# A change to a kernel

A Trainium2 kernel in raw Bass. Each change is traced through the code before it is run; then its result is given, and at the end why.

## The inputs

From the reference program:

~~~python
D_MODEL = 1024
BATCH = 1
SEQ = 256
DEPTH = 2
DEC_BATCH = 8
DEC_SEQ = 8
PAST_LEN = 2048
PAGE_SIZE = 128
N_META = 16
MIX_WIDTH = D_MODEL
POOL_WIDTH = MIX_WIDTH // 2
CONV_WIDTH = MIX_WIDTH - POOL_WIDTH
POOL_WINDOWS = (2, 4, 8, 16)
N_POOL_GROUPS = len(POOL_WINDOWS)
POOL_GROUP = POOL_WIDTH // N_POOL_GROUPS
POOL_BUF = max(POOL_WINDOWS) - 1
CONV_KERNEL = 31
CONV_BUF = CONV_KERNEL - 1
IN_COLS = POOL_WIDTH + 2 * CONV_WIDTH
D_FF = ((8 * D_MODEL // 3 + 255) // 256) * 256
N_EXPERTS = 8
TOP_K = 2
EXPERT_FF = 7 * D_MODEL // 2
N_DENSE = (DEPTH + 1) // 2
N_MOE = DEPTH // 2
RMS_EPS = 1e-6
LN_EPS = 1e-5
kernel_name = 'hybrid_pool_conformer_conv_decoder_step'
_drawn_inputs = setup_inputs
def setup_inputs(seed: int = 0) -> dict:
    key = jax.random.key(seed)
    ks = jax.random.split(key, 24)
    f32 = jnp.float32
    def nrm(k, shape, scale):
        return jax.random.normal(k, shape, f32) * scale
    return {
        'x_prompt': nrm(ks[0], (BATCH, SEQ, D_MODEL), 1.0),
        'x_sample': nrm(ks[1], (DEC_BATCH, DEC_SEQ, D_MODEL), 1.0),
        'state_pool': nrm(ks[2], (DEPTH, DEC_BATCH, POOL_BUF, POOL_WIDTH), 1.0),
        'state_conv': nrm(ks[3], (DEPTH, DEC_BATCH, CONV_BUF, CONV_WIDTH), 0.5),
        'meta_tokens': nrm(ks[4], (N_META, D_MODEL), 1.0),
        'norm1_g': 1.0 + nrm(ks[5], (DEPTH, D_MODEL), 0.02),
        'w_in': nrm(ks[6], (DEPTH, D_MODEL, IN_COLS), D_MODEL ** -0.5),
        'pool_w': nrm(ks[7], (DEPTH, N_POOL_GROUPS, POOL_GROUP, POOL_GROUP), POOL_GROUP ** -0.5),
        'pool_scale': 1.0 + nrm(ks[8], (DEPTH, POOL_WIDTH), 0.02),
        'conv_dw_w': nrm(ks[9], (DEPTH, CONV_KERNEL, CONV_WIDTH), CONV_KERNEL ** -0.5),
        'conv_dw_b': nrm(ks[10], (DEPTH, CONV_WIDTH), 0.02),
        'conv_ln_g': 1.0 + nrm(ks[11], (DEPTH, CONV_WIDTH), 0.02),
        'conv_ln_b': nrm(ks[12], (DEPTH, CONV_WIDTH), 0.02),
        'conv_pw_w': nrm(ks[13], (DEPTH, CONV_WIDTH, CONV_WIDTH), CONV_WIDTH ** -0.5),
        'w_out': nrm(ks[14], (DEPTH, MIX_WIDTH, D_MODEL), MIX_WIDTH ** -0.5),
        'norm2_g': 1.0 + nrm(ks[15], (DEPTH, D_MODEL), 0.02),
        'ffn_w_gate': nrm(ks[16], (N_DENSE, D_MODEL, D_FF), D_MODEL ** -0.5),
        'ffn_w_up': nrm(ks[17], (N_DENSE, D_MODEL, D_FF), D_MODEL ** -0.5),
        'ffn_w_down': nrm(ks[18], (N_DENSE, D_FF, D_MODEL), D_FF ** -0.5),
        'router_w': nrm(ks[19], (N_MOE, D_MODEL, N_EXPERTS), D_MODEL ** -0.5),
        'moe_w_gate': nrm(ks[20], (N_MOE, N_EXPERTS, D_MODEL, EXPERT_FF), D_MODEL ** -0.5),
        'moe_w_up': nrm(ks[21], (N_MOE, N_EXPERTS, D_MODEL, EXPERT_FF), D_MODEL ** -0.5),
        'moe_w_down': nrm(ks[22], (N_MOE, N_EXPERTS, EXPERT_FF, D_MODEL), EXPERT_FF ** -0.5),
        'final_norm_g': 1.0 + nrm(ks[23], (D_MODEL,), 0.02),
    }
def setup_inputs(seed=0):
    import zlib
    import numpy as np
    out = dict(_drawn_inputs(seed))
    spreads = {}
    factors = {}
    for name, (base, spread) in spreads.items():
        noise = np.random.default_rng([zlib.crc32(name.encode()), seed]).standard_normal(out[name].shape)
        drawn = base * np.exp(spread * noise) if base else spread * noise
        out[name] = jnp.asarray(drawn.astype(out[name].dtype))
    for name, factor in factors.items():
        out[name] = (out[name] * factor).astype(out[name].dtype)
    return out
~~~

## The kernel

This version passes the check below. Parts that the changes do not touch are left out, as marked.

~~~python
from contextlib import ExitStack
import concourse.bass as bass
from concourse import mybir
F32 = mybir.dt.float32
F32R = mybir.dt.float32r
I32 = mybir.dt.int32
# ... lines 7 to 12 stand in the diff
RAW = 6
SPLIT = 3
SLOT = 2048
RSQRT_SEED = float(0x5F3759DF)
def hybrid_trunk(nc, x_prompt, x_sample, state_pool, state_conv, meta_tokens, norm1_g, w_in, pool_w,
# ... lines 18 to 20 left out
    D = x_prompt.shape[2]
    SEQ, META = x_prompt.shape[1], meta_tokens.shape[0]
    DB, DS = x_sample.shape[0], x_sample.shape[1]
# ... lines 24 to 29 left out
    NE = router_w.shape[2]
    EF = moe_w_gate.shape[3]
    KD = D // P
    TP = META + SEQ
    T = TP + DB * DS
    TT = T // 3
# ... lines 36 to 40 left out
    PSEG, CSEG = PB + TP, CB + TP
    PS1, CS1 = PB + DS, CB + DS
    PEXT, CEXT = PSEG + DB * PS1, CSEG + DB * CS1
    HB = DB // 2
    WIN_ORDER = [2, 4, 3, 5, 1, 0]
    POOL_ORDER = (2, 3, 0, 1)
# ... lines 47 to 53 left out
    S_POOL_W, S_PW, S_OUT = S_LATE + 1, S_LATE + 2, S_LATE + 3
    MIX_SLOTS = 12 + N_DIAG
    DOWN_PARTS = [[6, 6, 5, 5], [6, 6, 5, 5], [8, 8, 6], [8, 8, 6]]
    FFN_BASE = MIX_SLOTS
    N_GU = 2 * (FF // 256)
    DOWN_BASE = FFN_BASE + N_GU
    MIX_BASE = [0, DOWN_BASE + sum(len(x) for x in DOWN_PARTS)]
    MOE_BASE = MIX_BASE[1] + MIX_SLOTS
# ... lines 62 to 74 stand in the diff
        for name in names:
            GROUP[name] = len(GROUP)
    plan(*[("x", k) for k in range(KD)], ("params",))
    for l in range(L):
# ... lines 79 to 88 left out
        plan(*[("state", l, i) for i in range(5)])
        if l == 0:
# ... lines 91 to 96 stand in the diff
        def sb(name, shape, dt=F32, at=ctx):
            return at.enter_context(nc.sbuf_tensor(name, shape, dt))
        raw = sb("raw", [P, RAW, SLOT])
        w_hi = sb("w_hi", [P, SPLIT, SLOT], F32R)
        w_lo = sb("w_lo", [P, SPLIT, SLOT], F32R)
        h = sb("h", [P, KD, T])
# ... lines 103 to 109 stand in the diff
        params = sb("params", [P, 64 + L * KC * TAPS])
        rw = sb("rw", [P, KD, NE])
        rwg = sb("rwg", [P, KD, NE])
        nt = sb("nt", [P, 3, 4])
# ... lines 114 to 153 left out
        moe = ctx
# ... lines 155 to 200 stand in the diff
        mm_done, evac = sem("mm_done"), sem("evac")
        consts = sem("consts")
        x_landed, par_landed, past_landed = sem("x_landed"), sem("par_landed"), sem("past_landed")
        x_hi_done, x_lo_done = sem("x_hi_done"), sem("x_lo_done")
        sq_ready, sums_done, sums_read = sem("sq_ready"), sem("sums_done"), sem("sums_read")
        ext_zero = sem("ext_zero")
        z_scaled, tanh_done, v_done = sem("z_scaled"), sem("tanh_done"), sem("v_done")
        pooled, pooled_hi, pooled_lo = sem("pooled"), sem("pooled_hi"), sem("pooled_lo")
# ... lines 209 to 212 left out
        diag_hi_done, diag_lo_done, factors_done = sem("diag_hi_done"), sem("diag_lo_done"), sem("factors_done")
        ln_centred, ln_sq = sem("ln_centred"), sem("ln_sq")
        ln_scaled, ln_act, ln_lo = sem("ln_scaled"), sem("ln_act"), sem("ln_lo")
        sq_pair, sq_sum = sem("sq_pair"), sem("sq_sum")
        packed = sem("packed")
        rw_landed, conv_step = sem("rw_landed"), sem("conv_step")
        gate_scaled, silu_done = sem("gate_scaled"), sem("silu_done")
        f_ready, f_hi_done, f_lo_done = sem("f_ready"), sem("f_hi_done"), sem("f_lo_done")
# ... lines 221 to 235 stand in the diff
            return GROUP[[("x", k), ("wout", 0, k), ("down", k)][i]] + 1
# ... lines 237 to 373 left out
        def split_hi_pass(act, p, i):
            n = MOE_BASE + i
            r, hi, _ = parts(n)
# ... lines 377 to 379 left out
        def split_lo_pass(dve, p, i):
            r, hi, lo = parts(MOE_BASE + i)
# ... lines 382 to 385 left out
        def _(sp):
            def reuse(n):
                sp.wait_ge(lo_done, n - RAW + 1)
            for t, r, m, name, row in PIECES:
                sp.dma_start(x_tok[r:r + m, t, :], SRC[name][row:row + m, :]).then_inc(x_landed, 16)
            for n, (src, nk, ncol) in enumerate(SLOTS):
                if is_diag(n):
                    continue
                if n >= RAW:
# ... lines 395 to 400 stand in the diff
                    todo += [(up_slot(j) + i, moe_w_up, i, j) for i in (0, 1)]
                    for jj in ([j - 1] if j else []) + ([j] if j == NJ - 1 else []):
                        todo += [(down_slot(jj) + i, moe_w_down, i, jj) for i in (0, 1)]
                    for i, w, half, jj in todo:
# ... lines 405 to 407 left out
                        if w is moe_w_down:
                            src = we[:, (4 * jj + 2 * half) * P:(4 * jj + 2 * half + 2) * P, :]
                            src = src.rearrange("a (k p) n -> p (a k) n", p=P)
                            dst = raw_slot(n).rearrange("p (k n) -> p k n", k=2)
                        else:
                            src = we[:, 4 * half * P:4 * (half + 1) * P, 512 * jj:512 * (jj + 1)]
# ... lines 414 to 419 stand in the diff
            n_over = sp.value_load(eids[0:1, 6:7], min_val=0, max_val=5)
            with sp.If(n_over > 0):
                with sp.Fori(0, n_over) as i:
# ... lines 423 to 428 stand in the diff
                    sp.wait_ge(fin_out, t + 1)
                    sp.dma_start(DST[name][row:row + m, :], yt[r:r + m, t, :]).then_inc(stored, 16)
                    n_out += 1
            sp.wait_ge(stored, 16 * n_out)
            sp.wait_ge(state_stored, 16 * 5 * L)
        @block.gpsimd
        def _(pool):
            step = [0]
            def link(ins):
                step[0] += 1
                ins.then_inc(pool_step, 1)
                pool.wait_ge(pool_step, step[0])
            link(nc.gpsimd.memset(ident[:], 0.0))
            link(nc.gpsimd.affine_select(out=ident[:], in_=ident[:], compare_op=ALU.not_equal, fill=1.0,
                                         base=0, pattern=[[-1, P]], channel_multiplier=1))
            link(nc.gpsimd.memset(ones[:], 1.0))
# ... lines 445 to 452 stand in the diff
                link(nc.gpsimd.memset(inv_cnt[:, t:t + 1], 1.0 / (t + 1)))
            nc.gpsimd.sem_inc(consts, 1)
# ... lines 455 to 477 left out
            def mixer_layer(l):
# ... lines 479 to 538 left out
                for i, (dst, rows) in enumerate(state_dsts(l)):
                    pool.wait_ge(evac, GROUP[("state", l, i)] + 1)
                    pool.dma_start(dst, state_io[0:rows, i, :]).then_inc(state_stored, 16)
# ... lines 542 to 544 left out
            def fold(x, out):
                n = 2 * NE
                while n > 2:
# ... lines 548 to 553 stand in the diff
            link(nc.gpsimd.tensor_tensor(n_chunks[:], over[:, 0, :], over[:, 1, :], ALU.add))
            link(nc.gpsimd.memset(key[:, 0, 0:1], 0.0))
            for e in range(1, NE):
                link(nc.gpsimd.tensor_tensor(key[:, 0, e:e + 1], key[:, 0, e - 1:e], n_chunks[:, e - 1:e], ALU.add))
            link(nc.gpsimd.tensor_copy(key_sum[:], key[:, 0, NE - 1:NE]))
            link(nc.gpsimd.tensor_scalar(key[:, 1, :], key[:, 0, :], 2.0, None, ALU.add))
            link(nc.gpsimd.tensor_scalar(key[:, 0, :], key[:, 0, :], 1.0, None, ALU.add))
            link(nc.gpsimd.tensor_tensor(key[:], key[:], over[:], ALU.mult))
            flat = key[:].rearrange("p c e -> p (c e)")
            for i in range(6):
# ... lines 564 to 584 stand in the diff
                while at[0] <= min(n, MOE_BASE - 1):
# ... lines 586 to 593 left out
        def split_hi_gu(act, i, s):
            r, hi, _ = parts(FFN_BASE + s)
# ... lines 596 to 598 left out
        def split_lo_gu(dve, i, s):
            r, hi, lo = parts(FFN_BASE + s)
# ... lines 601 to 603 left out
        def _(act):
# ... lines 605 to 712 left out
            for i, (_, rows) in enumerate(state_dsts(1)):
                q = GROUP[("state", 1, i)]
                act.wait_ge(mm_done, q + 1)
                nc.scalar.activation(state_io[0:rows, i, :], ps[0:rows, q % MM_BANKS, :], ACT.Copy).then_inc(evac, 1)
# ... lines 717 to 723 stand in the diff
                act.wait_ge(gather_done, p * 2 + 2)
# ... lines 725 to 737 stand in the diff
                        c = p * NJ + j
                        if i == gate_slot(j) + 1:
# ... lines 740 to 751 stand in the diff
                    if i == 0:
# ... lines 753 to 757 left out
            act.wait_ge(extra_done, 1)
            n_over = act.value_load(eids[0:1, 6:7], min_val=0, max_val=5)
            with act.If(n_over > 0):
                with act.Fori(0, n_over) as i:
# ... lines 762 to 770 stand in the diff
            step = [0]
            def link(ins):
                step[0] += 1
                ins.then_inc(dve_step, 1)
                dve.wait_ge(dve_step, step[0])
# ... lines 776 to 1044 left out
            def over_experts(ap):
                return ap.unsqueeze(2).broadcast_to([TT, 3, NE])
# ... lines 1047 to 1059 left out
            nc.vector.tensor_tensor(gt[:, :, 0], top[:, :, 1], top[:, :, 0], ALU.subtract).then_inc(gap_done, 1)
            for t in range(3):
# ... lines 1062 to 1127 stand in the diff
                dve.wait_ge(t_done, c + 1)
                nc.vector.tensor_tensor(act_f[:], act_s[:], U_, ALU.mult).then_inc(e_f, 1)
            def expert_pass(p):
# ... lines 1131 to 1159 stand in the diff
                    else:
                        after(i - 2)
            with dve.Fori(0, NE) as p:
                expert_pass(p)
            n_over = dve.value_load(eids[0:1, 6:7], min_val=0, max_val=5)
            with dve.If(n_over > 0):
                with dve.Fori(0, n_over) as i:
# ... lines 1167 to 1174 stand in the diff
                nc.vector.scalar_tensor_tensor(yt[:, t, :], yt[:, t, :], nt[0:TT, t, 1:2], gb[:, 1, :], ALU.mult, ALU.mult
                                               ).then_inc(fin_out, 1)
        @block.tensor
        def _(pe):
# ... lines 1179 to 1185 left out
            def mm3(out, a_hi, a_lo, b_hi, b_lo, start, stop):
                nc.tensor.matmul(out, a_hi, b_hi, start=start, stop=False)
                nc.tensor.matmul(out, a_hi, b_lo, start=False, stop=False)
                return nc.tensor.matmul(out, a_lo, b_hi, start=False, stop=stop)
            def dense_slot(n, ncol):
                size = slot_size(n)
                _, hi, lo = parts(n, size)
# ... lines 1193 to 1383 left out
            for c, ks in enumerate(DOWN_PARTS):
                outs = [group(("down", 2 * c + i)) for i in (0, 1)]
                k0 = 0
                for part, nk in enumerate(ks):
                    split_ready(n)
                    hi, lo = dense_slot(n, 256)
                    pe.wait_ge(f_lo_done, min(k0 + nk, NFT))
                    for i in (0, 1):
                        for k in range(nk):
                            cols = slice(P * i, P * (i + 1))
# ... lines 1394 to 1402 left out
            pe.wait_ge(hot_done, 1)
            for t in range(3):
                for u in range(t + 1):
                    nc.tensor.matmul(ps[0:TT, 7, NE * t:NE * (t + 1)], (before if u == t else ones)[0:TT, 0:TT],
                                     hot[:, u, :], start=(u == 0), stop=(u == t))
            for u in range(3):
# ... lines 1409 to 1433 stand in the diff
                        pe.wait_ge(lo_done, p * ES + (MOE_BASE + i + 1))
                        _, hi, lo = (x.rearrange("p (k n) -> p k n", k=4) for x in parts(MOE_BASE + i))
                        for k in range(4):
# ... lines 1437 to 1446 stand in the diff
                        _, hi, lo = (x.rearrange("p (k n) -> p k n", k=2) for x in parts(MOE_BASE + i))
                        for k in range(2):
# ... lines 1449 to 1457 stand in the diff
                    pe.wait_ge(e_silu, c + 1)
                    hidden(j, gate_slot(j), G_, g_done)
                    pe.wait_ge(e_f, c + 1)
# ... lines 1461 to 1486 stand in the diff
                expert_pass(p)
            pe.wait_ge(extra_done, 1)
            n_over = pe.value_load(eids[0:1, 6:7], min_val=0, max_val=5)
            with pe.If(n_over > 0):
# ... lines 1491 to 1497 stand in the diff
def kernel(**inputs):
# ... lines 1499 to 1518 left out
~~~

## The check

Each version is built for the chip and then run in the instruction-level simulator with its race detector on. The run must end, and the outputs must be finite and agree with the reference within bounds. A version can fail by a data race, a semaphore race, a deadlock, NaN or inf, wrong values, a read of memory that it has not written, or a refusal by the build. The simulator fills memory that was never written with NaN and refuses most reads of bytes that still belong to an earlier tile. The race detector takes semaphore waits and drains, with what follows from them, as order. Queue order serves between TensorE's matmuls and transposes, except in the row-tile case below; on another engine it does not order a compute instruction's write after an earlier compute instruction's read, whatever the distance. It also counts as data races, when nothing orders them, two engines on one PSUM bank and 32-partition quadrant, reads included; two matmuls from different row tiles of one tiling mode into one bank and quadrant; and two Pool instructions in which different Q7 cores both read or both write the same 16 partitions, the cores being counted from each operand's start partition. A wait on an engine's compute instruction covers its earlier compute instructions. Most reads of SBUF or PSUM bytes last written under another tensor's name are refused, padding included.

## Change 1, to the kernel above

~~~diff
--- before.py
+++ after.py
@@ -7,6 +7,7 @@
 U32 = mybir.dt.uint32
 ALU = mybir.AluOpType
 ACT = mybir.ActivationFunctionType
+AX = mybir.AxisListType
 ds = bass.ds
 P = 128
 MM_BANKS = 6
@@ -62,13 +63,15 @@
     NJ = EF // 512
     ES = 6 * NJ
     assert ES % RAW == 0
-    NSEL = NE + 6
+    CHUNKS = NE + 6
     def gate_slot(j):
         return 0 if j == 0 else 6 * j - 2
     def up_slot(j):
         return gate_slot(j) + 2
     def down_slot(j):
         return 6 * j + 8 if j < NJ - 1 else 6 * j + 4
+    def turn_slot(j):
+        return gate_slot(1) if j == 0 else down_slot(j - 1)
     HALF_DONE = (5, KD - 1)
     GROUP = {}
     def plan(*names):
@@ -91,6 +94,10 @@
             plan(*[("gu", u, i) for u in range(FF // 256) for i in range(4)])
             plan(*[("down", m) for m in range(KD)])
     N_GROUPS = len(GROUP)
+    xg = nc.dram_tensor("xg", (CHUNKS * P, D), F32, kind="Internal").ap()
+    obuf = nc.dram_tensor("obuf", ((CHUNKS + 1) * P, D), F32, kind="Internal").ap()
+    xg_chunks = xg.rearrange("(c p) d -> c p d", p=P)
+    obuf_chunks = obuf.rearrange("(c p) d -> c p d", p=P)
     with ExitStack() as ctx:
         def sem(name):
             return ctx.enter_context(nc.semaphore(name))
@@ -103,7 +110,8 @@
         ident = sb("ident", [P, P])
         ones = sb("ones", [P, P])
         before = sb("before", [P, P])
-        iota_slot = sb("iota_slot", [P, P])
+        earlier_e = sb("earlier_e", [P, NE, NE])
+        extra_base = sb("extra_base", [P, NE])
         iota_e = sb("iota_e", [P, NE])
         inv_cnt = sb("inv_cnt", [P, 16])
         state_io = sb("state_io", [DB * PB, 5, 512])
@@ -155,46 +163,48 @@
         gb = sb("gb", [TT, 2, D], F32, moe)
         yt = sb("yt", [TT, 3, D], F32, moe)
         hn = sb("hn", [TT, 3, D], F32, moe)
-        hn_hi = sb("hn_hi", [TT, 3, D], F32R, moe)
-        hn_lo = sb("hn_lo", [TT, 3, D], F32R, moe)
+        og = sb("og", [TT, 2, 3, D], F32, moe)
         xg_hi = sb("xg_hi", [P, KD, P], F32R, moe)
         xg_lo = sb("xg_lo", [P, KD, P], F32R, moe)
         act_s = sb("act_s", [P, 512], F32, moe)
         act_f = sb("act_f", [P, 512], F32, moe)
-        ft_hi = sb("ft_hi", [P, 4, P], F32R, moe)
-        ft_lo = sb("ft_lo", [P, 4, P], F32R, moe)
-        o_hi = sb("o_hi", [P, D], F32R, moe)
-        o_lo = sb("o_lo", [P, D], F32R, moe)
-        sel = sb("sel", [TT, 3, P], F32R, moe)
-        sel_t = sb("sel_t", [P, T], F32R, moe)
-        slot_gate = sb("slot_gate", [P, 1], F32, moe)
+        ft_hi = sb("ft_hi", [P, 2, 4, P], F32R, moe)
+        ft_lo = sb("ft_lo", [P, 2, 4, P], F32R, moe)
+        o = sb("o", [P, D], F32, moe)
+        xs = sb("xs", [P, D], F32, moe)
         lg = sb("lg", [TT, 3, NE], F32, moe)
         top = sb("top", [TT, 3, 8], F32, moe)
         top_i = sb("top_i", [TT, 3, 8], U32, moe)
         top_f = sb("top_f", [TT, 3, 2], F32, moe)
         gt = sb("gt", [TT, 3, 4], F32, moe)
-        hot1 = sb("hot1", [TT, 3, NE], F32, moe)
-        hot2 = sb("hot2", [TT, 3, NE], F32, moe)
+        hot2 = sb("hot2", [TT, 3, 2, NE], F32, moe)
         hot = sb("hot", [TT, 3, NE], F32, moe)
-        gates = sb("gates", [TT, 3, 2, NE], F32, moe)
-        posm = sb("posm", [TT, 3, NE], F32, moe)
-        posc = sb("posc", [TT, 3, 2, NE], F32, moe)
-        POS = sb("POS", [TT, 3, NSEL], F32, moe)
-        GT = sb("GT", [TT, 3, NSEL], F32, moe)
+        prod = sb("prod", [TT, 3, 2, NE], F32, moe)
+        rank = sb("rank", [TT, 3, 2], F32, moe)
+        jump = sb("jump", [TT, 3, 2], F32, moe)
+        row = sb("row", [TT, 3, 2], F32, moe)
+        row_i = sb("row_i", [TT, 3, 2], I32, moe)
+        lower = sb("lower", [TT, 2, 3], F32, moe)
+        part_gate = sb("part_gate", [TT, 2, 3], F32, moe)
+        out_row = sb("out_row", [TT, 2, 3], F32, moe)
+        out_row_i = sb("out_row_i", [TT, 2, 3], I32, moe)
+        out_gate = sb("out_gate", [TT, 2, 3], F32, moe)
         cnt = sb("cnt", [P, NE], F32, moe)
+        extra = sb("extra", [P, NE], F32, moe)
+        before_e = sb("before_e", [P, NE, NE], F32, moe)
+        key_e = sb("key_e", [P, NE], F32, moe)
         over = sb("over", [P, 2, NE], F32, moe)
         n_chunks = sb("n_chunks", [P, NE], F32, moe)
         key = sb("key", [P, 2, NE], F32, moe)
         pick = sb("pick", [P, 6, 2 * NE], F32, moe)
-        prod = sb("prod", [P, 6, 2 * NE], F32, moe)
+        pick_e = sb("pick_e", [P, 6, 2 * NE], F32, moe)
         key_sum = sb("key_sum", [P, 1], F32, moe)
-        prod3 = sb("prod3", [TT, 3, 2 * NE], F32, moe)
         eids_f = sb("eids_f", [P, 8], F32, moe)
         table_load = sb("table_load", [1, 1], F32, moe)
         eids = sb("eids", [P, 8], I32, moe)
         ps = ctx.enter_context(nc.psum_tensor("ps", [P, 8, 512], F32))
         SUM_BANK, TOKEN_SUMS = ps[:, 6, 0:T], ps[0:TT, 7, 0:3]
-        G_, U_, T_, X0, X1, X2 = (ps[:, i, :] for i in (0, 1, 2, 5, 6, 7))
+        G_, U_, T_, X0, X1 = (ps[:, i, :] for i in (0, 1, 2, 5, 6))
         D_ = ps[:, 3:5, :]
         landed = [sem(f"landed{i}") for i in range(RAW)]
         hi_done, lo_done, w_used = sem("hi_done"), sem("lo_done"), sem("w_used")
@@ -221,15 +231,20 @@
         state_stored = sem("state_stored")
         gb_landed, hn_sq = sem("gb_landed"), sem("hn_sq")
         rwg_done, logits_done, hot_done, ranks_done = sem("rwg_done"), sem("logits_done"), sem("hot_done"), sem("ranks_done")
-        gap_done, exp_done, hn_done, hn_hi_done, hn_lo_done = (sem(n) for n in ("gap_done", "exp_done", "hn_done", "hn_hi_done", "hn_lo_done"))
+        gap_done, exp_done, hn_done, hn_scaled = (sem(n) for n in ("gap_done", "exp_done", "hn_done", "hn_scaled"))
         tok_rstd = sem("tok_rstd")
         routed, extra_done = sem("routed"), sem("extra_done")
         top_done, route_step = sem("top_done"), sem("route_step")
-        sel_ready, gather_done, xg_hi_done, xg_lo_done = (sem(n) for n in ("sel_ready", "gather_done", "xg_hi_done", "xg_lo_done"))
+        filled, rows_done, x_sent, x_first, x_in = (
+            sem(n) for n in ("filled", "rows_done", "x_sent", "x_first", "x_in"))
+        gather_done, xg_hi_done, xg_lo_done = (sem(n) for n in ("gather_done", "xg_hi_done", "xg_lo_done"))
         g_done, u_done, e_silu, e_f, t_done, ft_hi_done, ft_lo_done, d_done = (
             sem(n) for n in ("g_done", "u_done", "e_silu", "e_f", "t_done", "ft_hi_done", "ft_lo_done", "d_done"))
-        o_hi_done, o_lo_done, comb_done, comb_read = (sem(n) for n in ("o_hi_done", "o_lo_done", "comb_done", "comb_read"))
-        selt_done, selt_read = sem("selt_done"), sem("selt_read")
+        o_done, o_stored, o_early = sem("o_done"), sem("o_stored"), sem("o_early")
+        o_last = [sem(f"o_last{i}") for i in (0, 1)]
+        o_last_stored, og_early = sem("o_last_stored"), sem("og_early")
+        og_late = [sem(f"og_late{t}") for t in range(3)]
+        out_rows_done, y_added = sem("out_rows_done"), sem("y_added")
         fin_sq, fin_out, stored = sem("fin_sq"), sem("fin_out"), sem("stored")
         dve_step, act_step, pool_step = sem("dve_step"), sem("act_step"), sem("pool_step")
         def h_group(i, k):
@@ -395,6 +410,11 @@
                     reuse(n)
                 dst = raw[:, n % RAW, 0:nk * ncol].rearrange("p (k n) -> p k n", k=nk)
                 sp.dma_start(dst, src).then_inc(landed[n % RAW], 16)
+                if FFN_BASE + RAW <= n <= FFN_BASE + RAW + CHUNKS:
+                    c = n - FFN_BASE - RAW
+                    for dst in ([xg_chunks[c]] if c < CHUNKS else []) + [obuf_chunks[c]]:
+                        sp.dma_start(dst.rearrange("p (k n) -> p k n", k=KD),
+                                     ones[:].unsqueeze(1).broadcast_to([P, KD, P])).then_inc(filled, 16)
             def load_expert(p, e):
                 for j in range(NJ):
                     todo = [(gate_slot(j) + i, moe_w_gate, i, j) for i in (0, 1)]
@@ -414,6 +434,15 @@
                             src = src.rearrange("a (k p) n -> p (a k) n", p=P)
                             dst = raw_slot(n).rearrange("p (k n) -> p k n", k=4)
                         sp.dma_start(dst, src).then_inc(landed[n % RAW], 16)
+                        if i == gate_slot(2):
+                            sp.wait_ge(gather_done, p * 2 + 2)
+                            sp.dma_start(xs[:], xg_chunks[ds(p + 1, 1)].rearrange("a p d -> p (a d)")
+                                         ).then_inc(x_in, 16)
+                        if i == gate_slot(3):
+                            sp.wait_ge(o_done, p * 2 + 2)
+                            sp.dma_start(obuf_chunks[ds(p, 1)].rearrange("a p d -> p (a d)"), o[:]
+                                         ).then_inc(o_stored, 16)
+            sp.wait_ge(filled, 16 * (2 * CHUNKS + 1))
             with sp.Fori(0, NE) as p:
                 load_expert(p, p)
             sp.wait_ge(extra_done, 1)
@@ -423,6 +452,14 @@
                     e = sp.value_load(eids[0:1, ds(i, 1)], min_val=0, max_val=NE - 1)
                     load_expert(i + NE, e)
                 sp.nop()
+            n_pass = n_over + NE
+            sp.wait_ge(o_stored, n_pass * 16 + 16)
+            sp.sem_inc(o_early, 1)
+            last_chunk = obuf_chunks[ds(n_pass, 1)].rearrange("a p d -> p (a d)")
+            for i in (0, 1):
+                sp.wait_ge(o_last[i], 1)
+                sp.dma_start(last_chunk[:, 512 * i:512 * (i + 1)], o[:, 512 * i:512 * (i + 1)]
+                             ).then_inc(o_last_stored, 16)
             n_out = 0
             for t, r, m, name, row in PIECES:
                 if name != "meta":
@@ -445,8 +482,11 @@
             link(nc.gpsimd.memset(before[:], 0.0))
             link(nc.gpsimd.affine_select(out=before[:], in_=before[:], compare_op=ALU.is_ge, fill=1.0,
                                          base=0, pattern=[[-1, P]], channel_multiplier=1))
-            link(nc.gpsimd.iota(iota_slot[:], pattern=[[1, P]], base=0, channel_multiplier=0,
+            link(nc.gpsimd.iota(extra_base[:], pattern=[[-P, NE]], base=P * (NE - 1), channel_multiplier=0,
                                 allow_small_or_imprecise_dtypes=True))
+            link(nc.gpsimd.memset(earlier_e[:], 1.0))
+            link(nc.gpsimd.affine_select(out=earlier_e[:], in_=earlier_e[:], compare_op=ALU.is_ge, fill=0.0,
+                                         base=-1, pattern=[[1, NE], [-1, NE]], channel_multiplier=0))
             link(nc.gpsimd.iota(iota_e[:], pattern=[[1, NE]], base=0, channel_multiplier=0,
                                 allow_small_or_imprecise_dtypes=True))
             for t in range(16):
@@ -548,6 +588,16 @@
                     n //= 2
                     link(nc.gpsimd.tensor_tensor(x[:, :, 0:n], x[:, :, 0:n], x[:, :, n:2 * n], ALU.add))
                 link(nc.gpsimd.tensor_tensor(out, x[:, :, 0], x[:, :, 1], ALU.add))
+            pool.wait_ge(filled, 16 * (2 * CHUNKS + 1))
+            pool.wait_ge(hn_scaled, 3)
+            pool.wait_ge(rows_done, 1)
+            for t in range(3):
+                for k in (0, 1):
+                    nc.gpsimd.indirect_dma_start(
+                        out=xg, out_offset=bass.IndirectOffsetOnAxis(ap=row_i[:, t, k:k + 1], axis=0),
+                        in_=hn[:, t, :], in_offset=None).then_inc(x_sent, 16)
+            pool.wait_ge(x_sent, 16 * 6)
+            pool.dma_start(xs[:], xg_chunks[0]).then_inc(x_first, 16)
             pool.wait_ge(routed, 1)
             for c in (0, 1):
                 link(nc.gpsimd.tensor_scalar(over[:, c, :], cnt[:], float(P * (c + 1)), None, ALU.is_gt))
@@ -564,21 +614,23 @@
                 link(nc.gpsimd.tensor_scalar(pick[:, i, :], flat, float(i + 1), None, ALU.is_equal))
             for i in range(6):
                 for c in (0, 1):
-                    link(nc.gpsimd.tensor_tensor(prod[:, i, NE * c:NE * (c + 1)], pick[:, i, NE * c:NE * (c + 1)],
+                    link(nc.gpsimd.tensor_tensor(pick_e[:, i, NE * c:NE * (c + 1)], pick[:, i, NE * c:NE * (c + 1)],
                                                  iota_e[:], ALU.mult))
-            fold(prod, eids_f[:, 0:6])
+            fold(pick_e, eids_f[:, 0:6])
             link(nc.gpsimd.tensor_tensor(eids_f[:, 6:7], key_sum[:], n_chunks[:, NE - 1:NE], ALU.add))
             link(nc.gpsimd.tensor_copy(eids[:, 0:7], eids_f[:, 0:7]))
-            for c in (0, 1):
-                link(nc.gpsimd.tensor_scalar(posc[:, :, c, :], posm[:], 1.0 - P * (c + 1), None, ALU.add))
-            for i in range(6):
-                for src, dst in ((posc, POS), (gates, GT)):
-                    for t in range(3):
-                        link(nc.gpsimd.tensor_tensor(prod3[:, t, :], src[:, t].rearrange("p c e -> p (c e)"),
-                                                     pick[0:TT, i, :], ALU.mult))
-                    fold(prod3, dst[:, :, NE + i])
-            link(nc.gpsimd.tensor_scalar(POS[:, :, NE:NSEL], POS[:, :, NE:NSEL], -1.0, None, ALU.add))
             pool.sem_inc(extra_done, 1)
+            def gather_outputs(i, t, done):
+                nc.gpsimd.indirect_dma_start(
+                    out=og[:, i, t, :], out_offset=None, in_=obuf,
+                    in_offset=bass.IndirectOffsetOnAxis(ap=out_row_i[:, i, t:t + 1], axis=0)).then_inc(done, 16)
+            pool.wait_ge(out_rows_done, 1)
+            pool.wait_ge(o_early, 1)
+            for t in range(3):
+                gather_outputs(0, t, og_early)
+            pool.wait_ge(o_last_stored, 32)
+            for t in range(3):
+                gather_outputs(1, t, og_late[t])
         def splitter(eng, split):
             at = [0]
             def to(n):
@@ -717,7 +769,7 @@
             act.wait_ge(tok_rstd, 1)
             for t in range(3):
                 act.wait_ge(hn_done, t + 1)
-                nc.scalar.activation(hn_hi[:, t, :], hn[:, t, :], ACT.Copy, scale=nt[0:TT, t, 1:2]).then_inc(hn_hi_done, 1)
+                nc.scalar.activation(hn[:, t, :], hn[:, t, :], ACT.Copy, scale=nt[0:TT, t, 1:2]).then_inc(hn_scaled, 1)
             act.wait_ge(gap_done, 1)
             nc.scalar.activation(gt[:, :, 1], gt[:, :, 0], ACT.Exp).then_inc(exp_done, 1)
             def gathered_hi(p):
@@ -725,13 +777,11 @@
                 for i, x in enumerate((X0, X1)):
                     nc.scalar.activation(xg_hi[:, 4 * i:4 * i + 4, :], x.rearrange("p (k s) -> p k s", k=4), ACT.Copy
                                          ).then_inc(xg_hi_done, 1)
-            def out_hi(p):
+            def out_copy(p):
                 act.wait_ge(d_done, p + 1)
-                act.wait_ge(selt_read, p * 2 + 2)
-                act.wait_ge(comb_read, p * 6 + 1)
+                act.wait_ge(o_stored, p * 16 + 16)
                 for i in (0, 1):
-                    nc.scalar.activation(o_hi[:, 512 * i:512 * (i + 1)], D_[:, i, :], ACT.Copy, scale=slot_gate[:, 0:1]
-                                         ).then_inc(o_hi_done, 1)
+                    nc.scalar.activation(o[:, 512 * i:512 * (i + 1)], D_[:, i, :], ACT.Copy).then_inc(o_done, 1)
             def expert_pass(p):
                 def after(i):
                     for j in range(NJ):
@@ -740,12 +790,12 @@
                             act.wait_ge(g_done, c + 1)
                             act.wait_ge(e_f, c + 1)
                             nc.scalar.activation(act_s[:], G_, ACT.Silu).then_inc(e_silu, 1)
-                        if i == (up_slot(0) + 1 if j == 0 else down_slot(j - 1) + 1):
+                        if i == turn_slot(j):
                             act.wait_ge(t_done, c + 2)
-                            nc.scalar.activation(ft_hi[:], T_.rearrange("p (k s) -> p k s", k=4), ACT.Copy
+                            nc.scalar.activation(ft_hi[:, j % 2], T_.rearrange("p (k s) -> p k s", k=4), ACT.Copy
                                                  ).then_inc(ft_hi_done, 1)
                     if i == 0:
-                        out_hi(p)
+                        out_copy(p)
                 nc.scalar.activation(table_load[:], ones[0:1, 0:1], ACT.Silu)
                 for i in range(ES):
                     split_hi_pass(act, p, i)
@@ -762,9 +812,11 @@
                     expert_pass(i + NE)
                 act.nop()
             n_pass = n_over + NE
-            out_hi(n_pass)
+            act.wait_ge(d_done, n_pass + 1)
+            act.wait_ge(o_early, 1)
+            nc.scalar.activation(o[:, 0:512], D_[:, 0, :], ACT.Copy).then_inc(o_last[0], 1)
             token_squares([(t, i) for t in range(3) for i in (0, 1)],
-                          lambda t, i: act.wait_ge(comb_read, n_pass * 6 + (2 * t + i + 2)), fin_sq)
+                          lambda t, i: act.wait_ge(y_added, 2 * t + i + 4), fin_sq)
         @block.vector
         def _(dve):
             split_to, split_at = splitter(dve, split_lo_dense)
@@ -1062,66 +1114,58 @@
                 nc.vector.max_index(out=top_i[:, t, :], in_max=top[:, t, :], in_values=lg[:, t, :]).then_inc(top_done, 1)
             dve.wait_ge(top_done, 5)
             link(nc.vector.tensor_copy(top_f[:], top_i[:, :, 0:2]))
-            experts = iota_e[0:TT].unsqueeze(1).broadcast_to([TT, 3, NE])
-            link(nc.vector.tensor_tensor(hot1[:], experts, over_experts(top_f[:, :, 0]), ALU.is_equal))
-            link(nc.vector.tensor_tensor(hot2[:], experts, over_experts(top_f[:, :, 1]), ALU.is_equal))
-            nc.vector.tensor_tensor(hot[:], hot1[:], hot2[:], ALU.add).then_inc(hot_done, 1)
+            link(nc.vector.tensor_tensor(hot2[:].rearrange("p t k e -> p (t k) e"),
+                                         iota_e[0:TT].unsqueeze(1).broadcast_to([TT, 6, NE]),
+                                         top_f[:].rearrange("p t k -> p (t k)").unsqueeze(2).broadcast_to([TT, 6, NE]),
+                                         ALU.is_equal))
+            nc.vector.tensor_tensor(hot[:], hot2[:, :, 0, :], hot2[:, :, 1, :], ALU.add).then_inc(hot_done, 1)
             dve.wait_ge(hot_done, 1)
             made(("state", 1, 4))
-            def hn_low(t):
-                dve.wait_ge(hn_hi_done, t + 1)
-                nc.vector.scalar_tensor_tensor(hn_lo[:, t, :], hn[:, t, :], nt[0:TT, t, 1:2], hn_hi[:, t, :].bitcast(F32),
-                                               ALU.mult, ALU.subtract).then_inc(hn_lo_done, 1)
-            hn_low(0)
-            hn_low(1)
+            def pick_expert(out, values):
+                link(nc.vector.tensor_tensor(prod[:], hot2[:], values, ALU.mult))
+                link(nc.vector.tensor_reduce(out[:].rearrange("p t k -> p (t k)"),
+                                             prod[:].rearrange("p t k e -> p (t k) e"), AX.X, ALU.add))
             dve.wait_ge(ranks_done, 1)
-            link(nc.vector.scalar_tensor_tensor(posm[:].rearrange("p t e -> p (t e)"), ps[0:TT, 7, 0:3 * NE], 1.0,
-                                                hot[:].rearrange("p t e -> p (t e)"), ALU.add, ALU.mult))
-            link(nc.vector.tensor_scalar(posm[:], posm[:], -1.0, None, ALU.add))
-            link(nc.vector.tensor_copy(POS[:, :, 0:NE], posm[:]))
-            def select(p):
-                for t in range(3):
-                    nc.vector.tensor_scalar(sel[:, t, :], iota_slot[0:TT, :], POS[:, t, ds(p, 1)], None, ALU.is_equal
-                                            ).then_inc(sel_ready, 1)
-            select(0)
-            hn_low(2)
+            pick_expert(rank, ps[0:TT, 7, 0:3 * NE].rearrange("p (t e) -> p t e", t=3).unsqueeze(2)
+                        .broadcast_to([TT, 3, 2, NE]))
+            link(nc.vector.tensor_copy(cnt[:], ps[:, 7, 3 * NE:4 * NE]))
+            link(nc.vector.tensor_scalar(extra[:], cnt[:], float(P), None, ALU.is_gt))
+            link(nc.vector.scalar_tensor_tensor(extra[:], cnt[:], float(2 * P), extra[:], ALU.is_gt, ALU.add))
+            link(nc.vector.tensor_tensor(before_e[:], extra[:].unsqueeze(1).broadcast_to([P, NE, NE]), earlier_e[:],
+                                         ALU.mult))
+            link(nc.vector.tensor_reduce(key_e[:], before_e[:], AX.X, ALU.add))
+            link(nc.vector.scalar_tensor_tensor(key_e[:], key_e[:], float(P), extra_base[:], ALU.mult, ALU.add))
+            pick_expert(jump, key_e[0:TT].unsqueeze(1).unsqueeze(1).broadcast_to([TT, 3, 2, NE]))
+            link(nc.vector.scalar_tensor_tensor(jump[:], rank[:], P - 0.5, jump[:], ALU.is_gt, ALU.mult))
+            link(nc.vector.scalar_tensor_tensor(row[:], top_f[:], float(P), rank[:], ALU.mult, ALU.add))
+            link(nc.vector.tensor_tensor(row[:], row[:], jump[:], ALU.add))
+            nc.vector.tensor_copy(row_i[:], row[:]).then_inc(rows_done, 1)
             dve.wait_ge(evac, N_GROUPS)
-            nc.vector.memset(sel_t[:].bitcast(F32), 0.0).then_inc(route_step, 1)
-            nc.vector.memset(slot_gate[:], 0.0).then_inc(route_step, 1)
             nc.vector.memset(D_, 0.0).then_inc(route_step, 1)
+            dve.wait_ge(route_step, 1)
+            dve.sem_inc(routed, 1)
+            dve.sem_inc(d_done, 1)
+            dve.sem_inc(o_stored, 16)
+            for s in (e_silu, e_f, t_done, ft_lo_done):
+                dve.sem_inc(s, 1)
             dve.wait_ge(exp_done, 1)
             link(nc.vector.tensor_scalar(gt[:, :, 2], gt[:, :, 1], 1.0, None, ALU.add))
             link(nc.vector.reciprocal(gt[:, :, 2], gt[:, :, 2]))
             link(nc.vector.tensor_tensor(gt[:, :, 3], gt[:, :, 1], gt[:, :, 2], ALU.mult))
-            link(nc.vector.tensor_tensor(gates[:, :, 0, :], hot1[:], over_experts(gt[:, :, 2]), ALU.mult))
-            link(nc.vector.tensor_tensor(gates[:, :, 1, :], hot2[:], over_experts(gt[:, :, 3]), ALU.mult))
-            link(nc.vector.tensor_tensor(gates[:, :, 0, :], gates[:, :, 0, :], gates[:, :, 1, :], ALU.add))
-            nc.vector.tensor_copy(gates[:, :, 1, :], gates[:, :, 0, :]).then_inc(route_step, 1)
-            nc.vector.tensor_copy(GT[:, :, 0:NE], gates[:, :, 0, :]).then_inc(route_step, 1)
-            nc.vector.tensor_copy(cnt[:], ps[:, 7, 3 * NE:4 * NE]).then_inc(route_step, 1)
-            dve.wait_ge(route_step, 6)
-            dve.sem_inc(routed, 1)
-            dve.sem_inc(selt_read, 2)
-            dve.sem_inc(d_done, 1)
-            for s in (e_silu, e_f, t_done, ft_lo_done, comb_read):
-                dve.sem_inc(s, 1)
+            link(nc.vector.tensor_tensor(lower[:, 0, :], row[:, :, 0], row[:, :, 1], ALU.is_lt))
+            link(nc.vector.tensor_tensor(lower[:, 1, :], row[:, :, 0], row[:, :, 1], ALU.is_ge))
+            for i, pick_row in enumerate((ALU.min, ALU.max)):
+                link(nc.vector.tensor_tensor(out_row[:, i, :], row[:, :, 0], row[:, :, 1], pick_row))
+                link(nc.vector.tensor_tensor(out_gate[:, i, :], lower[:, i, :], gt[:, :, 2], ALU.mult))
+                link(nc.vector.tensor_tensor(part_gate[:, i, :], lower[:, 1 - i, :], gt[:, :, 3], ALU.mult))
+            link(nc.vector.tensor_tensor(out_gate[:], out_gate[:], part_gate[:], ALU.add))
+            link(nc.vector.tensor_scalar(out_row[:], out_row[:], float(P), None, ALU.add))
+            nc.vector.tensor_copy(out_row_i[:], out_row[:]).then_inc(out_rows_done, 1)
             def gathered_lo(p):
                 for i, x in enumerate((X0, X1)):
                     dve.wait_ge(xg_hi_done, p * 2 + (i + 1))
                     nc.vector.tensor_tensor(xg_lo[:, 4 * i:4 * i + 4, :], x.rearrange("p (k s) -> p k s", k=4),
                                             xg_hi[:, 4 * i:4 * i + 4, :].bitcast(F32), ALU.subtract).then_inc(xg_lo_done, 1)
-            def out_lo(p):
-                for i in (0, 1):
-                    dve.wait_ge(o_hi_done, p * 2 + (i + 1))
-                    cols = slice(512 * i, 512 * (i + 1))
-                    nc.vector.scalar_tensor_tensor(o_lo[:, cols], D_[:, i, :], slot_gate[:, 0:1],
-                                                   o_hi[:, cols].bitcast(F32), ALU.mult, ALU.subtract).then_inc(o_lo_done, 1)
-            def add_outputs(p, parts_):
-                for i in parts_:
-                    t, half = divmod(i, 2)
-                    dve.wait_ge(comb_done, p * 6 + (i + 1))
-                    cols = yt[:, t, 512 * half:512 * (half + 1)]
-                    nc.vector.tensor_tensor(cols, cols, (X0, X1, X2)[i % 3][0:TT, :], ALU.add).then_inc(comb_read, 1)
             def hidden(c):
                 dve.wait_ge(u_done, c + 1)
                 dve.wait_ge(e_silu, c + 2)
@@ -1131,29 +1175,13 @@
                 def after(i):
                     for j in range(NJ):
                         c = p * NJ + j
-                        if i == up_slot(j) + 1 and j:
+                        if i == up_slot(j) + 1:
                             hidden(c)
-                        if i == (up_slot(0) + 1 if j == 0 else down_slot(j - 1) + 1):
+                        if i == turn_slot(j):
                             dve.wait_ge(ft_hi_done, c + 1)
-                            nc.vector.tensor_tensor(ft_lo[:], T_.rearrange("p (k s) -> p k s", k=4),
-                                                    ft_hi[:].bitcast(F32), ALU.subtract).then_inc(ft_lo_done, 1)
-                    if i == 0:
-                        out_lo(p)
-                    for q in range(3):
-                        if i == up_slot(0) + 1 + q:
-                            add_outputs(p, [q])
-                        if i == down_slot(0) + 1 + q:
-                            add_outputs(p, [3 + q])
-                    if i == gate_slot(4) + 1:
-                        dve.wait_ge(selt_done, p + 1)
-                        nc.vector.tensor_copy(sel_t[:], X0[:, 0:T]).then_inc(selt_read, 1)
-                        nc.vector.tensor_copy(slot_gate[:], X1[:, 0:1]).then_inc(selt_read, 1)
-                    if i == gate_slot(4) + 1:
-                        dve.wait_ge(extra_done, 1)
-                        select(p + 1)
+                            nc.vector.tensor_tensor(ft_lo[:, j % 2], T_.rearrange("p (k s) -> p k s", k=4),
+                                                    ft_hi[:, j % 2].bitcast(F32), ALU.subtract).then_inc(ft_lo_done, 1)
                 for i in range(ES):
-                    if i == up_slot(0) + 3:
-                        hidden(p * NJ)
                     split_lo_pass(dve, p, i)
                     if i == 0:
                         gathered_lo(p)
@@ -1167,8 +1195,19 @@
                     expert_pass(i + NE)
                 dve.nop()
             n_pass = n_over + NE
-            out_lo(n_pass)
-            add_outputs(n_pass, range(6))
+            dve.wait_ge(og_early, 48)
+            for t in range(3):
+                nc.vector.scalar_tensor_tensor(yt[:, t, :], og[:, 0, t, :], out_gate[:, 0, t:t + 1], yt[:, t, :],
+                                               ALU.mult, ALU.add).then_inc(y_added, 1)
+            dve.wait_ge(d_done, n_pass + 1)
+            nc.vector.tensor_copy(o[:, 512:1024], D_[:, 1, :]).then_inc(o_last[1], 1)
+            dve.wait_ge(y_added, 3)
+            for t in range(3):
+                dve.wait_ge(og_late[t], 16)
+                for half in (0, 1):
+                    cols = slice(512 * half, 512 * (half + 1))
+                    nc.vector.scalar_tensor_tensor(yt[:, t, cols], og[:, 1, t, cols], out_gate[:, 1, t:t + 1],
+                                                   yt[:, t, cols], ALU.mult, ALU.add).then_inc(y_added, 1)
             dve.wait_ge(fin_sq, 6)
             rstd_tokens()
             for t in range(3):
@@ -1409,25 +1448,17 @@
                 ins = nc.tensor.matmul(ps[:, 7, 3 * NE:4 * NE], ones[0:TT, :], hot[:, u, :], start=(u == 0), stop=(u == 2))
             ins.then_inc(ranks_done, 1)
             def gather(p, half):
-                pe.wait_ge(sel_ready, p * 3 + 3)
                 for m in range(4 * half, 4 * half + 4):
-                    for t in range(3):
-                        for src in (hn_hi, hn_lo):
-                            ins = nc.tensor.matmul((X0, X1)[half][:, P * (m % 4):P * (m % 4 + 1)],
-                                                   src[:, t, P * m:P * (m + 1)], sel[:, t, :],
-                                                   start=(t == 0 and src is hn_hi), stop=(t == 2 and src is hn_lo))
+                    ins = nc.tensor.transpose((X0, X1)[half][:, P * (m % 4):P * (m % 4 + 1)], xs[:, P * m:P * (m + 1)],
+                                              ident[:])
                 ins.then_inc(gather_done, 1)
-            def combine(p, outputs):
-                pe.wait_ge(o_lo_done, p * 2 + 2)
-                pe.wait_ge(selt_read, p * 2 + 2)
-                for i in outputs:
-                    t, half = divmod(i, 2)
-                    pe.wait_ge(comb_read, p * 6 + max(i - 1, 1))
-                    for o in (o_hi, o_lo):
-                        ins = nc.tensor.matmul((X0, X1, X2)[i % 3][0:TT, :], sel_t[:, TT * t:TT * (t + 1)],
-                                               o[:, 512 * half:512 * (half + 1)], start=(o is o_hi), stop=(o is o_lo))
-                    ins.then_inc(comb_done, 1)
             def expert_pass(p):
+                def turn(j):
+                    pe.wait_ge(e_f, p * NJ + (j + 2))
+                    pe.wait_ge(ft_lo_done, p * NJ + (j + 1))
+                    for k in range(4):
+                        ins = nc.tensor.transpose(T_[:, P * k:P * (k + 1)], act_f[:, P * k:P * (k + 1)], ident[:])
+                    ins.then_inc(t_done, 1)
                 def hidden(j, slot0, out, done):
                     for half in (0, 1):
                         i = slot0 + half
@@ -1437,10 +1468,12 @@
                             kk = 4 * half + k
                             ins = mm3(out, xg_hi[:, kk, :], xg_lo[:, kk, :], hi[:, k, :], lo[:, k, :], kk == 0, kk == 7)
                         ins.then_inc(done if half else w_used, 1)
+                        if i == turn_slot(0):
+                            turn(0)
                 def down(j):
                     pe.wait_ge(ft_lo_done, p * NJ + (j + 2))
                     if j == 0:
-                        pe.wait_ge(o_lo_done, p * 2 + 2)
+                        pe.wait_ge(o_done, p * 2 + 2)
                     for half in (0, 1):
                         i = down_slot(j) + half
                         pe.wait_ge(lo_done, p * ES + (MOE_BASE + i + 1))
@@ -1449,9 +1482,11 @@
                             for d in (0, 1):
                                 cols = slice(512 * d, 512 * (d + 1))
                                 kk = 2 * half + k
-                                ins = mm3(D_[:, d, :], ft_hi[:, kk, :], ft_lo[:, kk, :], hi[:, k, cols], lo[:, k, cols],
+                                ins = mm3(D_[:, d, :], ft_hi[:, j % 2, kk, :], ft_lo[:, j % 2, kk, :], hi[:, k, cols], lo[:, k, cols],
                                           j == 0 and kk == 0, j == NJ - 1 and kk == 3)
                         ins.then_inc(d_done if j == NJ - 1 and half else w_used, 1)
+                        if j < NJ - 1 and half == 0:
+                            turn(j + 1)
                 pe.wait_ge(xg_lo_done, p * 2 + 2)
                 for j in range(NJ):
                     c = p * NJ + j
@@ -1461,26 +1496,11 @@
                     hidden(j, up_slot(j), U_, u_done)
                     if j:
                         down(j - 1)
-                    if j < 2:
-                        combine(p, range(3 * j, 3 * j + 3))
-                    pe.wait_ge(e_f, c + 2)
-                    pe.wait_ge(ft_lo_done, c + 1)
-                    for k in range(4):
-                        ins = nc.tensor.transpose(T_[:, P * k:P * (k + 1)], act_f[:, P * k:P * (k + 1)], ident[:])
-                    ins.then_inc(t_done, 1)
-                    if j == 3:
-                        pe.wait_ge(comb_read, p * 6 + 7)
-                        for t in range(3):
-                            nc.tensor.transpose(X0[:, TT * t:TT * (t + 1)], sel[:, t, :].bitcast(F32), ident[0:TT, 0:TT])
-                        for t in range(3):
-                            ins = nc.tensor.matmul(X1[:, 0:1], sel[:, t, :].bitcast(F32), GT[:, t, ds(p, 1)],
-                                                   start=(t == 0), stop=(t == 2))
-                        ins.then_inc(selt_done, 1)
-                    if j >= NJ - 2:
-                        pe.wait_ge(selt_read, p * 2 + 4)
-                        gather(p + 1, j - (NJ - 2))
+                pe.wait_ge(x_in, p * 16 + 16)
+                gather(p + 1, 0)
+                gather(p + 1, 1)
                 down(NJ - 1)
-            pe.wait_ge(hn_lo_done, 3)
+            pe.wait_ge(x_first, 16)
             gather(0, 0)
             gather(0, 1)
             with pe.Fori(0, NE) as p:
@@ -1491,7 +1511,6 @@
                 with pe.Fori(0, n_over) as i:
                     expert_pass(i + NE)
                 pe.nop()
-            combine(n_over + NE, range(6))
 _INS = ['x_prompt', 'x_sample', 'state_pool', 'state_conv', 'meta_tokens', 'norm1_g', 'w_in', 'pool_w', 'pool_scale',
         'conv_dw_w', 'conv_dw_b', 'conv_ln_g', 'conv_ln_b', 'conv_pw_w', 'w_out', 'norm2_g', 'ffn_w_gate', 'ffn_w_up',
         'ffn_w_down', 'router_w', 'moe_w_gate', 'moe_w_up', 'moe_w_down', 'final_norm_g']
~~~

### Trace

1. Hunks in order.
- Constants: `CHUNKS = NE + 6`, `turn_slot`, and DRAM tensors `xg` (14·128 rows) and `obuf` (15·128 rows).
- Buffers: selection tiles go; `og`, `o`, `xs`, `row`, `out_row` and others come; `ft_hi`/`ft_lo` gain two halves; `X2` (bank 7) goes.
- Semaphores: `filled`, `rows_done`, `x_sent`, `x_first`, `x_in`, `o_done`, `o_stored`, `o_early`, `o_last`, `og_*`, `y_added` are new.
- SP: fills of DRAM, loads of `xs`, stores of `o`, final stores.
- Pool: new constants, six scatters, `xs` first load, output gathers; the per-slot work is removed.
- ACT: in-place `hn` scaling, `out_copy`, `ft` halves, first half of the last `o`.
- DVE: row arithmetic replaces selection; the in-pass block of `add_outputs`, `sel_t`, `slot_gate` and `select` is removed with its waits; new tail.
- PE: `gather` becomes transposes, `combine` goes, `turn` moves.

2. Are the fills complete? FF = 2816, so `N_GU` is 22, and n from `FFN_BASE + 6` to `FFN_BASE + 20` lies inside it. c runs 0..14: 14 fills of `xg` plus 15 of `obuf` = 29 = `2 * CHUNKS + 1`. SP and Pool both wait for 16·29, the full total, so partial increments cannot meet it. Every row is written before any read.

3. Are the rows right? `earlier_e` keeps 1 where e − e' − 1 ≥ 0, so `key_e` counts the extra chunks of lower experts. `jump` adds 128·key + 128·7 − 128·e when rank > 127.5, giving row 128·(8 + key − 1) + rank. Rank 130 with key 0 gives 1026, chunk 8, slot 2. This matches Pool's `key` numbering of 1, 2, ... With `n_over` at most 5, `n_pass` is at most 13; `xg_chunks[13]` and `obuf_chunks[13]` exist.

4. Can the first `gather` overwrite an unread bank 5 or 6? It waits `x_first`, which follows `hn_scaled` 3. That ACT increment covers its earlier state evacuations in printed order, the last five groups. The group before them is in the left-out part, but it feeds the residual that `hn` is made from. Nothing printed breaks this.

5. `xs` in the loop: SP at `gate_slot(2)` (slot 10) waits `gather_done` 2p+2, so PE has read `xs` for pass p; PE then waits `x_in` 16p+16 before `gather(p + 1)`. For p=0 these are 2 and 16; for p=7, 16 and 128. Only one load is in flight per value. X0/X1 are free because PE waited `xg_lo_done` 2p+2 earlier.

6. `o`: DVE seeds `o_stored` with 16 and `d_done` with 1. `out_copy(0)` waits 1 and 16; SP stores after `o_done` 2; `out_copy(1)` waits 32. `down(0)` waits `o_done` 2p+2 before overwriting `D_`. At the end SP waits 16·n_pass + 16, then `o_early` releases ACT's half; DVE's half follows `og_early`, hence `o_early`. ACT reads bank 3 and DVE bank 4, so no bank is shared.

7. Does `turn` deadlock? Slots: gate 0,1; up 2,3; gate(1) 4,5; up(1) 6,7; down(0) 8,9. `turn(0)` follows slot 4 and needs `hidden(0)`, in DVE's `after(3)`, which follows split 5; the ring of three then needs only slot 2 consumed. `turn(1)` follows slot 8 and needs `after(7)`, after split 9, needing slot 6. For j=6, up is 36,37 and `turn(6)` follows slot 38; `after(37)` follows split 39, needing slot 36. The exact split waits are left out, but this order is acyclic.

8. Does the `ft` parity clash? j=6 and the next pass's j=0 both use half 0. ACT writes it after `t_done` from the next `turn(0)`, which PE issues after `down(6)`, and a wait on an engine's compute instruction covers its earlier compute instructions. `T_` is protected by `ft_lo_done` p·7+(j+1) before each `turn(j)`.

9. Does the early output gather read rows not yet stored? A token's two rows belong to different experts, so the lower one is in a strictly earlier chunk, at most n_pass − 2, stored at `obuf` chunk n_pass − 1 or lower. `o_early` covers it; the late gathers wait `o_last_stored` 32. `y_added` counts 3, then 4..9, as ACT's `2 * t + i + 4` expects.

10. The waits removed with the DVE block: `selt_done`, `comb_done`, and `dve.wait_ge(extra_done, 1)` at `gate_slot(4) + 1`. The others guarded removed buffers. Did `extra_done` guard something that remains? DVE still runs `n_over = dve.value_load(eids[0:1, 6:7], ...)`, immediately after `with dve.Fori(0, NE) as p:` / `expert_pass(p)`. SP, ACT and PE each print `wait_ge(extra_done, 1)` just before their own load; DVE prints none, and its only one was the removed line.

11. Does another chain order it? The writer is Pool's `link(nc.gpsimd.tensor_copy(eids[:, 0:7], eids_f[:, 0:7]))`, followed by `pool.sem_inc(extra_done, 1)`. DVE's waits in passes 0 to 7 are on `u_done`, `e_silu`, `t_done`, `ft_hi_done`, `xg_hi_done` and the split semaphores, fed by ACT, PE and SP. Those engines wait `extra_done` only after their own eight passes, and no DVE wait in pass 7 needs anything issued after that. Pool's `x_first` reaches DVE through PE, but Pool issues that load before `routed` and before `eids`. Pool's later signals, `og_early` and `og_late`, are waited on after the load. So no happens-before path reaches it. In time Pool likely finishes long before eight passes end, so the value would be right, but the detector counts waits, not elapsed time. The Trainium skill's overview says the engines run in parallel and synchronize only through semaphores.

12. Weighing: rows, counts and slot order hold on the printed lines. The unordered pair on `eids`, Pool write against DVE load, is present on every schedule and is reached at the end of pass 7, before any output is compared. The six concurrent scatters into `xg` go to distinct rows and are a lesser doubt of the same class. The forecast is a data race report.

Verdict before the run: it fails with a data race (chance of passing: 7 in 100).

### Result

The version failed with a data race.

~~~text
RaceCondition: Single-core race (core 0)
READ(eids) without proper synchronization with prior op WRITE(eids) which is Pool instruction #230, but this READ is only synchronized with Pool instructions through #179.
Prior Instruction I-1375 :  PL TensorCopy wait:S[pool_step]>=180 out=[dt.int32@eids_set:[[8, 128], [1, 7]]] in=[dt.float32@eids_f_set:[[8, 128], [1, 7]]]  update:S[pool_step]++1
Current Instruction I-4593 : DVE TensorLoad out=[R[DVE_tmp_load_eids_4592]] in=[dt.int32@eids_set+6:[[8, 1], [1, 1]]] 
~~~

## Trying a fix

Step 10 found it, and step 11 ruled out other chains. The message's Pool write #230 is the `tensor_copy` into `eids`; DVE's I-4593 loads `eids_set+6`, ordered only through #179. DVE needs its own wait on `extra_done`, just before `value_load`, as on the other engines.

~~~diff
--- before.py
+++ after.py
@@ -1190,4 +1190,5 @@
             with dve.Fori(0, NE) as p:
                 expert_pass(p)
+            dve.wait_ge(extra_done, 1)
             n_over = dve.value_load(eids[0:1, 6:7], min_val=0, max_val=5)
             with dve.If(n_over > 0):
~~~

Pool raises `extra_done` after `link` has waited for the `eids` copy, so the new wait orders DVE's load. It cannot close a cycle: Pool raises it before waiting on `out_rows_done` or `o_early`. The overflow passes and the new tail have yet to be shown by the run; the early `obuf` gathers beside the last-chunk stores, in distinct rows, are the chief remaining doubt. A pass is more likely than not. Chance of passing: 77 in 100.

The patched version passed the check.

The patched version passed: the ordered `eids` load removes the reported race, the new tail ran clean, and the doubted `obuf` gathers beside the last-chunk stores raised no race. The value of `n_over` is not printed, so the pass does not show whether any overflow pass ran. It was not run on a chip. The patch cures the fault with one edge and undoes none of the change; DVE only has to hold at the load if Pool is late.

## Why change 1 failed

The deciding rule comes from the check: semaphore waits make order, elapsed time does not. Before the change, the wait stood just before `select(p + 1)` inside each pass, so the later load was ordered as a by-product.

On a chip Pool would likely finish long before DVE's eighth pass ends (not run); nothing guarantees it, and a stale count would give DVE a trip count unlike the other engines'.

The trace in hindsight. Step 11 and step 10's finding about `extra_done` decided it, and they hold. Step 10's list of the other removed waits is short: it misses `o_hi_done` in `out_lo`. Nor did all of them guard removed buffers: `comb_done` and `selt_done` guarded DVE's reads of `X0` and `X1`, which stay. The change removes those reads, so the step's conclusion stands. Recounted: 14 + 15 = 29 fills, row 1026 in chunk 8 slot 2, `turn(6)` after slot 38, `y_added` 4 to 9. Step 4 leans on left-out lines for the group before the state evacuations, and step 7 on left-out split waits. The patched version leaves all those lines as they are, so its pass settles these doubts and step 12's doubt about the six scatters for the check. The run showed no second fault.

To carry over. When a change removes an engine's wait on a semaphore, list every later read and write on that engine, register loads of loop counts included, that the wait also ordered, and find what still orders each.
